# A change to a kernel

A Trainium2 kernel in raw Bass. Each change is traced through the code before it is run; then its result is given, and at the end why.

## The inputs

From the reference program:

~~~python
D_MODEL = 1024
BATCH = 1
SEQ = 256
DEPTH = 1
HEAD_DIM = 64
NSA_HEADS = 8
NSA_KV_GROUPS = 2
NSA_HPG = NSA_HEADS // NSA_KV_GROUPS
NSA_WIDTH = NSA_HEADS * HEAD_DIM
NSA_KV_COLS = NSA_KV_GROUPS * HEAD_DIM
FOX_HEADS = 8
FOX_WIDTH = FOX_HEADS * HEAD_DIM
CMP_BLOCK = 32
CMP_STRIDE = 16
CMP_HIDDEN = 256
SEL_BLOCK = 64
SEL_TOPN = 16
SEL_Q_BLOCK = 32
WINDOW = 512
Q_BLOCK = 128
N_EXPERTS = 32
TOP_K = 4
D_FF = D_MODEL
SWIGLU_LIMIT = 7.0
SWIGLU_ALPHA = 1.702
RMS_EPS = 1e-6
NEG_INF = -1e30
FORCED_SCORE = 1e9
S1 = NSA_WIDTH
S2 = S1 + 6 * NSA_KV_COLS
S3 = S2 + 3 * NSA_HEADS
S4 = S3 + 3 * FOX_WIDTH
S5 = S4 + FOX_HEADS
D_IN = S5 + 2 * D_MODEL
kernel_name = 'hybrid_nsa_fox_moe_block'
~~~

The reference program's inputs, by name, type and shape:

~~~text
x: float32 [1, 256, 1024]
g_attn: float32 [1, 1024]
w_in: float32 [1, 1024, 4896]
qn_nsa: float32 [1, 64]
kn_cmp: float32 [1, 64]
kn_sel: float32 [1, 64]
kn_win: float32 [1, 64]
pos_cmp_k: float32 [1, 32, 64]
w_ck1: float32 [1, 2048, 256]
b_ck1: float32 [1, 256]
w_ck2: float32 [1, 256, 64]
b_ck2: float32 [1, 64]
pos_cmp_v: float32 [1, 32, 64]
w_cv1: float32 [1, 2048, 256]
b_cv1: float32 [1, 256]
w_cv2: float32 [1, 256, 64]
b_cv2: float32 [1, 64]
b_nsa_gate: float32 [1, 24]
qn_fox: float32 [1, 64]
kn_fox: float32 [1, 64]
b_forget: float32 [1, 8]
w_up_nsa: float32 [1, 512, 1024]
w_up_fox: float32 [1, 512, 1024]
b_merge: float32 [1, 2048]
w_out: float32 [1, 1024, 1024]
g_mlp: float32 [1, 1024]
w_router: float32 [1, 1024, 32]
b_router: float32 [1, 32]
w_e_gate: float32 [1, 32, 1024, 1024]
b_e_gate: float32 [1, 32, 1024]
w_e_up: float32 [1, 32, 1024, 1024]
b_e_up: float32 [1, 32, 1024]
w_e_down: float32 [1, 32, 1024, 1024]
b_e_down: float32 [1, 32, 1024]
~~~

## The kernel

This version passes the check below. Parts that the changes do not touch are left out, as marked.

~~~python
from contextlib import ExitStack
import concourse.bass as bass
from concourse import mybir
ALU = mybir.AluOpType
ACT = mybir.ActivationFunctionType
F32 = mybir.dt.float32
F32R = mybir.dt.float32r
I32 = mybir.dt.int32
AX = mybir.AxisListType
P = 128
T = 256
NT = T // P
D = 1024
KD = D // P
DH = 64
DE = DH + 1
HN = 8
G = 2
HF = 8
NC = 16
CMP_BLOCK, CMP_STRIDE = 32, 16
E = 32
C = 64
ROUNDS = T // C
# ... lines 25 to 30 left out
EX_ORDER = (7, 3, 6, 4, 5, 0, 1, 2)
EX_SLOTS = len(EX_ORDER)
IN_HEADS = EX_SLOTS
STEPS = 4
# ... lines 35 to 41 left out
def build(nc, a, out):
    with ExitStack() as ctx:
        def sb(name, shape, dt=F32):
            return ctx.enter_context(nc.sbuf_tensor(name, shape, dt))
        def sem(name):
            return ctx.enter_context(nc.semaphore(name))
        banks = [ctx.enter_context(nc.psum_tensor(f"bank{i}", [P, 512], F32)) for i in range(4)]
        bank45 = ctx.enter_context(nc.psum_tensor("bank45", [P, 2, 512], F32))
        bank67 = ctx.enter_context(nc.psum_tensor("bank67", [P, 2, 512], F32))
        PJ = [banks[0], banks[1]]
        S = [banks[2], banks[3]]
        TB = [bank45[:, 0, :], bank45[:, 1, :]]
        OB = [bank67[:, 0, :], bank67[:, 1, :]]
# ... lines 55 to 57 left out
        ring = sb("ring", [P, EX_SLOTS, 4096])
        spare = sb("spare", [P, 2, 4096])
        x = sb("x", [P, NT, D])
        with ExitStack() as parts:
            oT_hi = parts.enter_context(nc.sbuf_tensor("oT_hi", [P, 4, 2, T], F32R))
        xn = sb("xn", [P, NT, D])
# ... lines 64 to 66 left out
        with ExitStack() as parts:
            parts.enter_context(nc.sbuf_tensor("expert_rows", [P, 1536], F32))
            bias_parts = parts.enter_context(nc.sbuf_tensor("bias_parts", [P, 2, 512], F32R))
        OT_PLACE = (0, 3, 1, 2)
        heads = sb("heads", [P, 7200])
# ... lines 72 to 74 left out
        work = sb("work", [P, 2304])
        vrow = rows[0:R_ALL, 3712:3712 + P]
        vcol = sb("vcol", [P, R_ALL])
        scaled = sb("scaled", [P, 21])
        w_c2 = late[:, 1024:1280].rearrange("p (v c n) -> p v c n", v=2, c=2)
        w_r = sb("w_r", [P, KD, E])
        ident = sb("ident", [P, P])
        causal = sb("causal", [P, T])
        upto = sb("upto", [P, P])
        before = upto
        ones = sb("ones", [P, P])
        own_head = sb("own_head", [P, HN])
        cmask = sb("cmask", [P, NT, NC])
        cneg = sb("cneg", [P, NT, NC])
        slot_no = sb("slot_no", [P, C])
        t_pos = sb("t_pos", [P, NT])
        small = sb("small", [P, 760])
# ... lines 92 to 98 stand in the diff
        gain_m = sb("gain_m", [P, KD])
        def tok(off, n):
            return rows[:, off:off + NT * n * DE].rearrange("p (t h d) -> p t h d", t=NT, h=n)
        o = 0
        q_tok = rows[:, o:o + NT * HN * DH].rearrange("p (t i u d) -> p t i u d", t=NT, u=G, d=DH); o += NT * HN * DH
# ... lines 104 to 126 left out
        ex_lead = [hflat_x[:, 512 * i:512 * i + 512].rearrange("p (k s) -> p k s", s=2 * C) for i in range(2)]
        ex_tail = hflat_x[:, 1024:1536].rearrange("p (k s) -> p k s", s=2 * C)
        e_g, e_sig, e_u, e_h, e_y = (hb(2560 + 512 * i) for i in range(5))
        e_hT = hb(5120).rearrange("p (k h s) -> p k h s", h=2, s=C)
        b_down = heads[0:E, 6176:7200]
# ... lines 132 to 146 left out
        gate = sm_(48, "p (t n) -> p t n", t=NT)
# ... lines 148 to 154 left out
        tot = sm_(8)
# ... lines 156 to 176 left out
        hotT = work[:, 896:1152].rearrange("p (t q) -> p t q", t=NT)
        combT = work[0:E, 1152:1408].rearrange("p (t q) -> p t q", t=NT)
        logits = work[:, 1472:1536].rearrange("p (t e) -> p t e", t=NT)
        x_in = [sem(f"x_in{t}") for t in range(NT)]
        vec_in, small_in, ebias_in, bdown_in, out_sent = map(sem, (
            "vec_in", "small_in", "ebias_in", "bdown_in", "out_sent"))
        gain_rows_in, kv_lead_in, w_c2_in, w_r_in = map(sem, ("gain_rows_in", "kv_lead_in", "w_c2_in", "w_r_in"))
        gain_turned, gain_kept = sem("gain_turned"), sem("gain_kept")
        ring_in = [sem(f"ring_in{i}") for i in range(EX_SLOTS)] + [sem("in_heads")]
        spare_in = [sem(f"spare_in{i}") for i in range(2)]
        vrow_set, pool_step, consts_made = map(sem, ("vrow_set", "pool_step", "consts_made"))
        mean_made, inv_made = sem("mean_made"), sem("inv_made")
        order_made = sem("order_made")
        v_step, a_step, v_loop_step = sem("vector_step"), sem("scalar_step"), sem("vector_loop_step")
        vec_turned, vec_kept = sem("vec_turned"), sem("vec_kept")
        xn_made, xn_turned, hT_made = sem("xn_made"), sem("xn_turned"), sem("hT_made")
        hT_hi_made, hT_lo_made = sem("hT_hi_made"), sem("hT_lo_made")
        hi_made, chunk_used = sem("hi_made"), sem("chunk_used")
        lo_made, lo_made_v = sem("low_made_by_gpsimd"), sem("low_made_by_vector")
        proj_done, proj_read_a, proj_read_v = sem("proj_done"), sem("proj_read_a"), sem("proj_read_v")
        gates_kept, gates_tanh, f_abs, f_exp, f_ln, f_neg = map(sem, (
            "gates_kept", "gates_tanh", "f_abs", "f_exp", "f_ln", "f_neg"))
        f_summed, f_placed = sem("f_summed"), sem("f_placed")
        kv_turned, blk_made, hid_done, hid_in, hid_tanh, hid_made, hid_rows, hid_turned = map(sem, (
            "kv_turned", "blk_made", "hid_done", "hid_in", "hid_tanh", "hid_made", "hid_rows", "hid_turned"))
        ck_done, ck_kept, ck_turned, ck_ready = map(sem, ("ck_done", "ck_kept", "ck_turned", "ck_ready"))
        turned, kept_a, kept_v = sem("turned"), sem("kept_a"), sem("kept_v")
        cs_done, cs_max, cs_exp, cp_made, cp_turned, cpT_made = map(sem, (
            "cs_done", "cs_max", "cs_exp", "cp_made", "cp_turned", "cpT_made"))
        s_done, s_max, p_made, p_scaled, p_turned, pT_made, o_done = map(sem, (
            "s_done", "s_max", "p_made", "p_scaled", "p_turned", "pT_made", "o_done"))
        merge_done, merge_made = sem("merge_done"), sem("merge_made")
        oT_hi_made, oT_lo_made, up_done, y_made, yT_hi_made, yT_lo_made, out_used, out_done = map(sem, (
# ... lines 210 to 217 stand in the diff
        hotw_made, hotw_turned, hotT_made = sem("hotw_made"), sem("hotw_turned"), sem("hotT_made")
        half_done = {m: sem(f"expert_{m}_half_done") for m in ("gate", "up", "down")}
        mat_done = {m: sem(f"expert_{m}_done") for m in ("gate", "up", "down")}
        g_made, sig_made, up_read, eh_made, eh_turned, ehT_made = map(sem, (
            "g_made", "sig_made", "up_read", "eh_made", "eh_turned", "ehT_made"))
        y_kept, spread_done, added, rows_added = map(sem, (
            "y_kept", "spread_done", "added", "rows_added"))
# ... lines 225 to 231 left out
        N_UNITS = N_WIDE + len(UNITS)
# ... lines 233 to 260 left out
        view, arrives, n_in = {}, {}, [0] * (EX_SLOTS + 1)
        for name, pieces, k, n in BLOCKS:
            s = slot_of[name]
            place = heads if s == IN_HEADS else ring[:, s, :]
# ... lines 265 to 269 left out
        MERGE, UP, OUT, N_PIECES = N_SPLIT, N_SPLIT + 16, N_SPLIT + 16 + KD, N_SPLIT + 16 + 2 * KD
# ... lines 271 to 285 left out
        ex_freed = [[(turned, N_UNITS)], [low_done(OUT)], [(y_made, KD)], [low_done(OUT + 3), low_done(OUT + 4)],
# ... lines 287 to 308 left out
            for w, (k, n) in split_piece(j)[0]:
                last = vec.tensor_tensor(w_lo[:, k, n], w, w_hi[:, k, n], ALU.subtract)
            last.then_inc(made, 1)
        def wait_block(eng, name):
            s, v = arrives[name]
# ... lines 314 to 323 stand in the diff
            return len(BODY) * (u + BODY[i][2]) - 2 + i
        fills = len(BODY) * STEPS // EX_SLOTS
        ex_src = {"gate": "w_e_gate", "up": "w_e_up", "down": "w_e_down"}
        def col(ap, n):
            return ap.unsqueeze(2).to_broadcast([ap.shape[0], ap.shape[1], n])
        @block.sync
        def _(sp):
            for t in range(NT):
                sp.dma_start(x[:, t, :], a["x"][0, P * t:P * t + P, :]).then_inc(x_in[t], 16)
            def load(name, pieces):
                for u, (src, c0, w) in enumerate(pieces):
                    part = slice(DH * u, DH * u + DH) if name == "up_nsa" else slice(0, P)
                    sp.dma_start(view[name][part, :, c0:c0 + w], src).then_inc(ring_in[slot_of[name]], 16)
            sp.wait_ge(vrow_set, 1)
            sp.dma_start(vrow[R_GA:R_GA + 8, :], a["g_attn"][0].rearrange("(r n) -> r n", r=8)).then_inc(gain_rows_in, 16)
            sp.dma_start(view["kv"][:, 0:4, :], w_in[:, 0:4, C_KV:C_KV + 512]).then_inc(kv_lead_in, 16)
            sp.dma_start(view["kv"][:, 4:8, :], w_in[:, 4:8, C_KV:C_KV + 512]).then_inc(ring_in[slot_of["kv"]], 16)
            load("kw", BLOCKS[1][1])
            for c0, w, name in ((B_GATE, 24, "b_nsa_gate"), (B_GATE + 24, 8, "b_forget"), (B_CK2, DH, "b_ck2"),
                                (B_CV2, DH, "b_cv2"), (B_ROUTER, E, "b_router")):
                sp.dma_start(brow[:, c0:c0 + w], a[name]).then_inc(small_in, 16)
            for r0, nr, name in ((R_GM, 8, "g_mlp"), (R_BK1, 2, "b_ck1"), (R_BV1, 2, "b_cv1"), (R_BM, 16, "b_merge")):
                sp.dma_start(vrow[r0:r0 + nr, :], a[name][0].rearrange("(r n) -> r n", r=nr)).then_inc(vec_in, 16)
            for r0, name in ((R_QN, "qn_nsa"), (R_KC, "kn_cmp"), (R_KS, "kn_sel"), (R_KW, "kn_win"),
                             (R_QF, "qn_fox"), (R_KF, "kn_fox")):
                n = G if r0 in (R_QN, R_KC, R_KS, R_KW) else 1
                sp.dma_start(vrow[r0:r0 + 1, 0:n * DH].rearrange("r (u d) -> r u d", u=n),
                             a[name].unsqueeze(1).to_broadcast([1, n, DH])).then_inc(vec_in, 16)
            for r0, name in ((R_PK, "pos_cmp_k"), (R_PV, "pos_cmp_v")):
                sp.dma_start(vrow[r0:r0 + 16, :], a[name][0].rearrange("(r u) d -> r (u d)", u=2)).then_inc(vec_in, 16)
            def load_late():
                sp.dma_start(w_c2[:, 0, :, :], a["w_ck2"][0].rearrange("(c p) n -> p c n", p=P)).then_inc(w_c2_in, 16)
                sp.dma_start(w_c2[:, 1, :, :], a["w_cv2"][0].rearrange("(c p) n -> p c n", p=P)).then_inc(w_c2_in, 16)
                sp.dma_start(w_r[:, :, :], a["w_router"][0].rearrange("(k p) n -> p k n", p=P)).then_inc(w_r_in, 16)
                sp.dma_start(gain_m[:, :].rearrange("p (h k) -> p h k", h=2),
                             a["g_mlp"][0].rearrange("(h p k) -> p h k", h=2, p=P)).then_inc(gain_in, 16)
            def source(m, h, e):
                src = a[ex_src[m]][0, bass.ds(e, 1)] if not isinstance(e, int) else a[ex_src[m]][0, e:e + 1]
                return src.rearrange("o (h p k) n -> h p (o k n)", h=2, p=P)[h]
            def load_half(m, h, e, place):
                s = EX_ORDER[place % EX_SLOTS]
# ... lines 365 to 378 stand in the diff
                else:
                    e = sp.snap(sp.to_reg(it & (E - 1)), min_val=0, max_val=E - 1)
                    e_before = sp.snap(sp.to_reg((it - 1) & (E - 1)), min_val=0, max_val=E - 1)
                    now, prev = sp.to_reg(it), sp.to_reg(it - 1)
# ... lines 383 to 399 stand in the diff
            for i, (name, pieces, k, n) in enumerate(BLOCKS):
                if name == "up_nsa":
                    load_spares()
                    expert_head(0, 1)
                if name == "cv1":
                    sp.wait_ge(squared, NT)
                elif in_ring.index(name) >= len(RING):
                    for user in freed[in_ring[in_ring.index(name) - len(RING)]]:
                        sp.wait_ge(*user)
# ... lines 409 to 412 left out
                if name == "fv":
                    for q in range(4):
                        for m, bias in enumerate(("b_e_gate", "b_e_up")):
                            sp.dma_start(e_bias[E * q:E * q + E, m, :],
                                         a[bias][0][:, 512 * (q // 2):512 * (q // 2) + 512]).then_inc(ebias_in, 16)
# ... lines 418 to 437 stand in the diff
                else:
                    sp.wait_ge(rows_added, total + total)
                sp.dma_start(out[0, P * t:P * t + P, :], x[:, t, :]).then_inc(out_sent, 16)
            sp.wait_ge(out_sent, 32)
        @block.gpsimd
        def _(pool):
            n = [0]
            def step(ins):
                n[0] += 1
                ins.then_inc(pool_step, 1)
                pool.wait_ge(pool_step, n[0])
            nc.gpsimd.memset(vrow, 1.0).then_inc(vrow_set, 1)
            step(nc.gpsimd.memset(minus_half, -0.5))
            step(nc.gpsimd.memset(ident[:, :], 0.0))
            nc.gpsimd.affine_select(out=ident[:, :], in_=ident[:, :], compare_op=ALU.not_equal, fill=1.0,
                                    base=0, pattern=[[-1, P]], channel_multiplier=1).then_inc(consts_made, 1)
            step(nc.gpsimd.memset(ones[:, :], 1.0))
            nc.gpsimd.affine_select(out=upto[:, :], in_=ones[:, :], compare_op=ALU.is_ge, fill=0.0,
                                    base=0, pattern=[[1, P]], channel_multiplier=-1)
            step(nc.gpsimd.iota(causal[:, :], pattern=[[1, T]], base=0, channel_multiplier=0,
                                allow_small_or_imprecise_dtypes=True))
            nc.gpsimd.affine_select(out=causal[:, :], in_=causal[:, :], compare_op=ALU.is_ge, fill=NEG,
                                    base=P, pattern=[[-1, T]], channel_multiplier=1)
            nc.gpsimd.iota(t_pos[:, :], pattern=[[P, NT]], base=0, channel_multiplier=1,
                           allow_small_or_imprecise_dtypes=True)
            nc.gpsimd.iota(slot_no[:, :], pattern=[[1, C]], base=0, channel_multiplier=0,
                           allow_small_or_imprecise_dtypes=True)
            nc.gpsimd.iota(round_off[:, :], pattern=[[-C, ROUNDS]], base=-1, channel_multiplier=0,
# ... lines 466 to 469 left out
            step(nc.gpsimd.affine_select(out=cmask[:, :, :], in_=cmask[:, :, :], compare_op=ALU.is_ge, fill=0.0,
                                         base=1 - CMP_BLOCK, pattern=[[P, NT], [-CMP_STRIDE, NC]], channel_multiplier=1))
            step(nc.gpsimd.iota(cneg[:, :, :], pattern=[[0, NT], [CMP_STRIDE, NC]], base=CMP_BLOCK - 1, channel_multiplier=0,
                                allow_small_or_imprecise_dtypes=True))
            nc.gpsimd.affine_select(out=cneg[:, :, :], in_=cneg[:, :, :], compare_op=ALU.is_ge, fill=NEG,
                                    base=1 - CMP_BLOCK, pattern=[[P, NT], [-CMP_STRIDE, NC]], channel_multiplier=1)
# ... lines 476 to 489 left out
            step(nc.gpsimd.affine_select(out=own_head[:, :], in_=own_head[:, :], compare_op=ALU.is_ge, fill=0.0,
                                         base=0, pattern=[[-NC, HN]], channel_multiplier=1))
            nc.gpsimd.affine_select(out=own_head[:, :], in_=own_head[:, :], compare_op=ALU.is_ge, fill=0.0,
                                    base=NC - 1, pattern=[[NC, HN]], channel_multiplier=-1)
# ... lines 494 to 510 left out
        def _(act):
            n = [0]
            def step(ins):
                n[0] += 1
                ins.then_inc(a_step, 1)
                act.wait_ge(a_step, n[0])
# ... lines 517 to 549 left out
            for i in range(12):
# ... lines 551 to 570 left out
                elif b == 1:
# ... lines 572 to 574 left out
                    if t == 1:
                        act.wait_ge(gates_kept, 2)
                        nc.scalar.activation(gate[:, :, :], gates[:, :, 0:24], ACT.Tanh, scale=0.5).then_inc(gates_tanh, 1)
# ... lines 578 to 634 left out
            act.dma_start(b_down, a["b_e_down"][0]).then_inc(bdown_in, 16)
# ... lines 636 to 661 left out
            def keep_hot(done):
                act.wait_ge(hotw_turned, done)
                nc.scalar.activation(hotT, bank45[:, 1, 0:T].rearrange("p (t q) -> p t q", t=NT), ACT.Copy).then_inc(hotT_made, 1)
            def keep_y(done):
                act.wait_ge(mat_done["down"], done)
                nc.scalar.activation(e_y, banks[3][:, :], ACT.Copy).then_inc(y_kept, 1)
            def expert(it, first):
                if not first:
                    keep_hot(it)
                    keep_y(it)
                act.wait_ge(g_made, it + 1)
                nc.scalar.activation(e_sig, e_g, ACT.Sigmoid, scale=SWISH).then_inc(sig_made, 1)
            expert(0, True)
            act.wait_ge(route_made, 1)
            total = act.value_load(total_i[0:1, 0:1], min_val=E, max_val=ROUNDS * E)
# ... lines 677 to 684 left out
        def _(dve):
            n = [0]
            def step(ins):
                n[0] += 1
                ins.then_inc(v_step, 1)
                dve.wait_ge(v_step, n[0])
            n_inv = [0]
            def inv_rms(dst, src, width):
                nc.vector.tensor_scalar(dst, src, 1.0 / width, EPS, ALU.mult, ALU.add).then_inc(mean_made, 1)
# ... lines 694 to 698 left out
            def keep_hT_tile(gain_col, bank_list, base, t):
                for j in range(2):
                    dve.wait_ge(xn_turned, base + 2 * t + j + 1)
# ... lines 702 to 729 left out
            def head_mean(i, n_heads):
# ... lines 731 to 733 left out
                nc.vector.tensor_scalar(rrq[:, 0:n_heads], ssq[:, 0:n_heads], 1.0 / DH, EPS, ALU.mult, ALU.add).then_inc(mean_made, 1)
# ... lines 735 to 791 left out
            nc.vector.tensor_copy(hid_a, S[0][:, 0:P]).then_inc(hid_rows, 1)
# ... lines 793 to 811 left out
            nc.vector.scalar_tensor_tensor(out=hflat, in0=hid_b, scalar=1.0, in1=hid_a, op0=ALU.add, op1=ALU.mult).then_inc(hid_made, 1)
            head_scale(7, 0, HF, fk_tok[:, 1, :, 0:DH])
            dve.wait_ge(f_summed, 1)
            nc.vector.tensor_tensor(before[:, :], upto[:, :], ident[:, :], ALU.subtract).then_inc(order_made, 1)
# ... lines 816 to 825 left out
            nc.vector.tensor_scalar(ck_r[0:NC, :], ck_ss[0:NC, :], 1.0 / DH, EPS, ALU.mult, ALU.add).then_inc(mean_made, 1)
# ... lines 827 to 832 left out
            nc.vector.tensor_copy(vc16, S[1][0:NC, P:2 * P]).then_inc(ck_kept, 1)
# ... lines 834 to 879 left out
            nc.vector.tensor_copy(cpT, S[1][:, 0:T].rearrange("p (t q) -> p t q", t=NT)).then_inc(cpT_made, 1)
# ... lines 881 to 883 left out
            def row_max(i, u):
# ... lines 885 to 891 left out
                nc.vector.tensor_tensor_reduce(sm[u][:, P:384], S[u][:, P:384], mask[:, :], scale, -NEG * 2,
                                               ALU.add, ALU.min, nmx[:, u, 1:2]).then_inc(s_max, 1)
# ... lines 894 to 934 left out
            for c in range(KD):
# ... lines 936 to 941 left out
                nc.vector.tensor_tensor(yT[:, c, :], yT[:, c, :], tmp_up, ALU.add).then_inc(y_made, 1)
# ... lines 943 to 957 left out
            for m in range(2):
                nc.vector.scalar_tensor_tensor(out=bias_parts[:, m, :], in0=bias_hi[:, m, :], scalar=less_hi[:, 0:1],
                                               in1=e_bias[:, m, :], op0=ALU.mult, op1=ALU.add).then_inc(bias_made, 1)
# ... lines 961 to 965 left out
            def mean_of(t):
                nc.vector.tensor_scalar(rr[:, t:t + 1], ss[:, t:t + 1], 1.0 / D, EPS, ALU.mult, ALU.add).then_inc(mean_made, 1)
# ... lines 968 to 983 left out
            dve.wait_ge(lg_done, 2)
# ... lines 985 to 995 left out
            step(nc.vector.tensor_reduce(tot[:, 0:2], above[:, :, :], AX.X, ALU.add))
            nc.vector.tensor_scalar(tot[:, 2:4], tot[:, 0:2], -1.0, float(TOPK), ALU.mult, ALU.add)
            step(nc.vector.tensor_tensor_scan(work[:, 320:384], in_tile[:, :], work[:, 256:320], 0.0, ALU.mult, ALU.add))
            step(nc.vector.tensor_tensor(count, count, col(tot[:, 2:4], E), ALU.is_le))
            step(nc.vector.tensor_tensor(count, count, equal, ALU.mult))
            nc.vector.tensor_tensor(chosen, above[:, :, :], count, ALU.add).then_inc(sel_made, 1)
            dve.wait_ge(sel_made, 1)
            dve.wait_ge(lg_exp, 1)
            step(nc.vector.tensor_tensor(comb, lg[:, :, :], chosen, ALU.mult))
            step(nc.vector.tensor_reduce(tot[:, 4:6], comb, AX.X, ALU.add))
            step(nc.vector.reciprocal(tot[:, 6:8], tot[:, 4:6]))
            nc.vector.tensor_tensor(comb, comb, col(tot[:, 6:8], E), ALU.mult).then_inc(comb_made, 1)
            dve.wait_ge(comb_made, 1)
            dve.wait_ge(pos_done, 1)
            step(nc.vector.scalar_tensor_tensor(out=above[:, :, :], in0=TB[1][:, 0:NT * E].rearrange("p (t e) -> p t e", t=NT),
                                                scalar=1.0, in1=chosen, op0=ALU.add, op1=ALU.mult))
            for t in range(NT):
                nc.vector.scalar_tensor_tensor(out=hot[:, t, :, :], in0=slot_no[:, :].unsqueeze(1).to_broadcast([P, 2, C]), scalar=1.0,
                                               in1=above[:, t, 0:2].unsqueeze(2).to_broadcast([P, 2, C]),
                                               op0=ALU.add, op1=ALU.is_equal).then_inc(hot_made, 1)
            steps = ROUNDS * E
            nc.vector.memset(route[:, steps * 4:], 0.0)
            rt = route[:, 0:steps * 4].rearrange("p (r e j) -> p r e j", r=ROUNDS, e=E)
            for t in range(NT):
                last = nc.vector.tensor_tensor(rt[:, :, :, t], above[:, t, :].unsqueeze(1).to_broadcast([P, ROUNDS, E]),
                                               col(round_off[:, :], E), ALU.add)
            for t in range(NT):
                last = nc.vector.tensor_copy(rt[:, :, :, 2 + t], comb[:, t, :].unsqueeze(1).to_broadcast([P, ROUNDS, E]))
            step(last)
            dve.wait_ge(load_counted, 1)
            step(nc.vector.tensor_reduce(tot[:, 0:1], S[1][:, 0:E], AX.X, ALU.max))
            step(nc.vector.tensor_scalar(tot[:, 1:2], tot[:, 0:1], float(C), None, ALU.is_gt))
            for r in range(2, ROUNDS):
# ... lines 1029 to 1036 stand in the diff
                    k[0] += 1
                    ins.then_inc(v_loop_step, 1)
                    dve.wait_ge(v_loop_step, it * CHAIN + k[0])
                rv = route[:, :].rearrange("p (s j) -> p s j", j=4)
                rcols = rv[:, it:it + 4, :] if isinstance(it, int) else rv[:, bass.ds(it, 4), :]
                chain(nc.vector.tensor_copy(now.rearrange("p (s j) -> p s j", j=4), rcols))
                if not first:
                    keep_hT(it)
                keep_x(it, u)
                if u % 2 == 0:
                    for t in range(NT):
                        for i in range(2):
                            j = 4 * (2 + i) + t
                            last = nc.vector.tensor_scalar(hot[:, t, i, :], slot_no[:, :], now[:, j:j + 1], None, ALU.is_equal)
                        last.then_inc(hot_made, 1)
                if not first:
                    dve.wait_ge(hotw_turned, it)
                for t in range(NT):
                    last = nc.vector.tensor_scalar(hotw[:, t, :, :], slot_no[:, :].unsqueeze(1).to_broadcast([P, 2, C]),
                                                   now[:, t:t + 1], now[:, 2 + t:3 + t], ALU.is_equal, ALU.mult)
# ... lines 1057 to 1064 stand in the diff
                    add_rows(it - 1)
                dve.wait_ge(mat_done["up"], it + 1)
                nc.vector.tensor_scalar(e_u, banks[2][:, :], LIMIT, -LIMIT, ALU.min, ALU.max).then_inc(up_read, 1)
                dve.wait_ge(up_read, it + 1)
                dve.wait_ge(g_made, it + 1)
                chain(nc.vector.scalar_tensor_tensor(out=e_u, in0=e_u, scalar=1.0, in1=e_g, op0=ALU.add, op1=ALU.mult))
                dve.wait_ge(sig_made, it + 1)
                nc.vector.tensor_tensor(e_h.rearrange("q (k p) -> q p k", k=4), e_u.rearrange("q (p k) -> q p k", k=4),
                                        e_sig.rearrange("q (p k) -> q p k", k=4), ALU.mult).then_inc(eh_made, 1)
                assert k[0] == CHAIN
            def keep_hT(done):
                dve.wait_ge(eh_turned, done)
                nc.vector.tensor_copy(e_hT, bank45[:, 0, :].rearrange("p (k h s) -> p k h s", h=2, s=C)).then_inc(ehT_made, 1)
            def next_sel(it, u):
                e1 = (it + 1) & (E - 1)
                sel = sel_cols[:, :, e1:e1 + 1] if isinstance(e1, int) else sel_cols[:, :, bass.ds(e1, 1)]
                dve.wait_ge(half_done["up"], it)
                nc.vector.tensor_copy(e_sel[:, (u + 1) % 2, :].rearrange("p (h s) -> p h s", h=2),
                                      sel.to_broadcast([P, 2, C])).then_inc(sel_ready, 1)
            def keep_x(i, u):
                if u % 2 == 0:
                    dst, c = ex_tail, 4
                else:
                    dst, c = ex_lead[((u + 1) // 2) % 2], 0
# ... lines 1089 to 1101 stand in the diff
                    dve.wait_ge(spread_done, i * 4 + j + 1)
                    ins = nc.vector.tensor_tensor(x[:, t, 512 * h:512 * h + 512], x[:, t, 512 * h:512 * h + 512],
                                                  bank67[:, j % 2, :], ALU.add)
                    ins.then_inc(added if t == 0 else rows_added, 1)
            dve.wait_ge(gain_in, 16)
            keep_x(-1, -1)
            dve.wait_ge(comb_turned, 1)
            nc.vector.tensor_copy(combT, bank45[0:E, 1, T:2 * T].rearrange("p (t q) -> p t q", t=NT)).then_inc(combT_made, 1)
            expert(0, 0, True)
            dve.wait_ge(route_made, 1)
            total = dve.value_load(total_i[0:1, 0:1], min_val=E, max_val=ROUNDS * E)
            for u in range(1, STEPS):
                expert(u, u, False)
            with dve.Fori(STEPS, total, STEPS) as base:
                for u in range(STEPS):
                    expert(base + u, u, False)
            keep_hT(total)
            add_rows(dve.value_load(total_i[0:1, 1:2], min_val=E - 1, max_val=ROUNDS * E - 1))
        @block.tensor
        def _(pe):
            mm = nc.tensor.matmul
            def turn_rows(src, t, bank_list):
                for j in range(2):
                    for k in range(4):
                        c = P * (4 * j + k)
                        last = nc.tensor.transpose(bank_list[2 * t + j][:, P * k:P * k + P], src[:, t, c:c + P], ident[:, :])
                    last.then_inc(xn_turned, 1)
            pe.wait_ge(consts_made, 1)
            for _ in range(10):
                mm(OB[0][:, 0:P], ident[:, :], ident[:, :], start=True, stop=True)
            pe.wait_ge(gain_rows_in, 16)
            nc.tensor.transpose(TB[0][:, 0:KD], vrow[0:KD, :], ident[0:KD, 0:KD]).then_inc(gain_turned, 1)
            for t in range(NT):
                pe.wait_ge(xn_made, t + 1)
                turn_rows(xn, t, [PJ[0], PJ[1], S[0], S[1]])
# ... lines 1137 to 1169 left out
            nc.tensor.transpose(TB[0][:, 0:R_ALL], vrow[:, :], ident[0:R_ALL, 0:R_ALL]).then_inc(vec_turned, 1)
# ... lines 1171 to 1195 left out
            nc.tensor.transpose(S[0][:, P:2 * P], hid_a, ident[:, :]).then_inc(hid_turned, 1)
# ... lines 1197 to 1217 left out
            mm(S[1][:, 0:P], spread[:, :], vc16, start=True, stop=True).then_inc(ck_turned, 1)
# ... lines 1219 to 1282 left out
            def scores(i):
                if i < 8:
# ... lines 1285 to 1289 left out
                    for u in range(2):
                        mm(S[u][:, P:384], qT[rows_of(u), i % 4, P:T], kT[rows_of(u), :], start=True, stop=True).then_inc(s_done, 1)
                    return
                for u in range(2):
# ... lines 1294 to 1296 left out
                    mm(S[u][:, P:384], fqT[:, h, P:T], fkT[:, h, :], start=True, stop=True).then_inc(s_done, 1)
# ... lines 1298 to 1381 left out
            def turn_sums(t, j):
                for k in range(4):
                    c = P * (4 * j + k)
                    last = nc.tensor.transpose(turned_banks[2 * t + j][:, P * k:P * k + P], x[:, t, c:c + P], ident[:, :])
# ... lines 1386 to 1398 left out
            turn_sums(1, 0)
            pe.wait_ge(w_r_in, 16)
            router(0, 0)
            pe.wait_ge(summed, 3)
            turn_sums(1, 1)
# ... lines 1404 to 1412 stand in the diff
            mm(TB[1][:, 0:E], before[:, :], chosen[:, 0, :], start=True, stop=True)
            mm(TB[1][:, E:2 * E], ones[:, :], chosen[:, 0, :], start=True, stop=False)
            mm(TB[1][:, E:2 * E], before[:, :], chosen[:, 1, :], start=False, stop=True).then_inc(pos_done, 1)
            mm(S[1][:, 0:E], ones[:, :], chosen[:, 0, :], start=True, stop=False)
            mm(S[1][:, 0:E], ones[:, :], chosen[:, 1, :], start=False, stop=True).then_inc(load_counted, 1)
            def gather(n, half, newest):
                if newest:
                    pe.wait_ge(hot_made, n)
                for k in range(4):
                    c = P * (4 * half + k)
                    for t in range(NT):
# ... lines 1424 to 1437 stand in the diff
                if h == 0 and m != "down":
                    pe.wait_ge(sel_ready, it + 1)
                    mm(bank[:, :], e_sel[:, u % 2, :], bias_parts[:, (m == "up") * 1, :], start=True, stop=False)
                for k in range(4):
                    kk = 4 * h + k
                    for half in range(2):
# ... lines 1444 to 1450 stand in the diff
                    if not (isinstance(i, int) and i == 0):
                        pe.wait_ge(rows_added, i * 2)
# ... lines 1453 to 1459 stand in the diff
            def h_of(kk):
                return e_hT[:, kk % 4, kk // 4, :]
            def turn_hot(done):
                pe.wait_ge(hotw_made, done)
                for t in range(NT):
                    last = nc.tensor.transpose(bank45[:, 1, P * t:P * t + P], hotw[:, t, :, :].rearrange("p u s -> p (u s)"), ident[:, :])
                last.then_inc(hotw_turned, 1)
            def turn_h(done):
                pe.wait_ge(eh_made, done)
# ... lines 1469 to 1481 stand in the diff
                    gather(None, 1, False)
                else:
# ... lines 1484 to 1515 stand in the diff
            pe.wait_ge(comb_made, 1)
            for t in range(NT):
                last = nc.tensor.transpose(bank45[0:E, 1, T + P * t:T + P * t + P], comb[:, t, :], ident[:, :])
            last.then_inc(comb_turned, 1)
            pe.wait_ge(bias_made, 2)
            keep_warm(2)
            expert(0, 0, True)
            pe.wait_ge(route_made, 1)
            total = pe.value_load(total_i[0:1, 0:1], min_val=E, max_val=ROUNDS * E)
# ... lines 1525 to 1533 stand in the diff
            product("down", 0, banks[3], h_of, None, total, -1)
            product("down", 1, banks[3], h_of, None, total, -1)
            scatter(last_step, 0)
            scatter(last_step, 1)
_INS = ['x', 'g_attn', 'w_in', 'qn_nsa', 'kn_cmp', 'kn_sel', 'kn_win', 'pos_cmp_k', 'w_ck1', 'b_ck1', 'w_ck2', 'b_ck2',
        'pos_cmp_v', 'w_cv1', 'b_cv1', 'w_cv2', 'b_cv2', 'b_nsa_gate', 'qn_fox', 'kn_fox', 'b_forget', 'w_up_nsa',
        'w_up_fox', 'b_merge', 'w_out', 'g_mlp', 'w_router', 'b_router', 'w_e_gate', 'b_e_gate', 'w_e_up', 'b_e_up',
        'w_e_down', 'b_e_down']
def kernel(**inputs):
    import numpy as _np
    import concourse.bacc as _bacc
# ... lines 1545 to 1556 left out
~~~

## The check

Each version is built for the chip and then run in the instruction-level simulator with its race detector on. The run must end, and the outputs must be finite and agree with the reference within bounds. A version can fail by a data race, a semaphore race, a deadlock, NaN or inf, wrong values, a read of memory that it has not written, or a refusal by the build. The simulator fills memory that was never written with NaN and refuses most reads of bytes that still belong to an earlier tile.

## Change 1, to the kernel above

~~~diff
--- before.py
+++ after.py
@@ -92,7 +92,7 @@
         route = heads[:, 5632:5632 + (ROUNDS * E + 2 * STEPS) * 4]
         in_tile = sb("in_tile", [P, NT * E])
         round_off = sb("round_off", [P, ROUNDS])
-        total_i = sb("total_i", [1, 2], I32)
+        total_i = sb("total_i", [1, 3], I32)
         e_sel = sb("e_sel", [P, 2, 2 * C], F32R)
         sel_cols = sb("sel_cols", [P, 2, E])
         less_hi = sb("less_hi", [P, 1])
@@ -210,8 +210,8 @@
             "oT_hi_made", "oT_lo_made", "up_done", "y_made", "yT_hi_made", "yT_lo_made", "out_used",
             "out_done"))
         squared, xn_ready, summed, lg_moved, lg_exp, comb_made = map(sem, ("squared", "xn_ready", "summed", "lg_moved", "lg_exp", "comb_made"))
-        lg_done, sel_made, pos_done, route_made, comb_turned, combT_made, bd_done, bd_added = map(sem, (
-            "lg_done", "sel_made", "pos_done", "route_made", "comb_turned", "combT_made", "bd_done", "bd_added"))
+        lg_done, sel_made, pos_done, route_made, comb_turned, combT_made = map(sem, (
+            "lg_done", "sel_made", "pos_done", "route_made", "comb_turned", "combT_made"))
         hot_made, gathered, ex_made = sem("hot_made"), sem("gathered"), sem("ex_made")
         bias_hi_made, bias_made, sel_ready, gain_in = map(sem, ("bias_hi_made", "bias_made", "sel_ready", "gain_in"))
         last_half, load_counted = sem("last_out_half"), sem("load_counted")
@@ -314,10 +314,7 @@
             eng.wait_ge(ring_in[s], v)
         BODY = [("gate", 0, 0), ("down", 0, 1), ("down", 1, 1), ("gate", 1, 0), ("up", 0, 0), ("up", 1, 0)]
         HEAD = [("gate", 0), ("gate", 1), ("up", 0), ("up", 1)]
-        EARLIER = [("gate", 0, 1), ("gate", 1, 1), ("up", 0, 1), ("up", 1, 1),
-                   ("gate", 0, 2), ("down", 0, 1), ("down", 1, 1), ("gate", 1, 2)]
-        SPARES = (EX_SLOTS, EX_SLOTS + 1)
-        def ex_order(m, h, u, first=False):
+        def ex_place(m, h, u, first=False):
             if first:
                 return HEAD.index((m, h))
             i = [(bm, bh) for bm, bh, _ in BODY].index((m, h))
@@ -365,14 +362,14 @@
                 sp.dma_start(ring[:, s, :], source(m, h, e)).then_inc(ring_in[s], 16)
             def load_spares():
                 for h in range(2):
-                    sp.dma_start(spare[:, h, :], source("up", h, 1)).then_inc(spare_in[h], 16)
+                    sp.dma_start(spare[:, h, :], source("gate", h, E - 1)).then_inc(spare_in[h], 16)
             def expert_head(first, end):
                 for m, h in HEAD[first:end]:
                     sp.wait_ge(vrow_set, 1)
-                    for user in ex_freed[ex_order(m, h, 0, True)]:
+                    for user in ex_freed[ex_place(m, h, 0, True)]:
                         sp.wait_ge(*user)
-                    load_half(m, h, 0, ex_order(m, h, 0, True))
-            def expert_body(base, u):
+                    load_half(m, h, 0, ex_place(m, h, 0, True))
+            def expert_body(base, u, last=False):
                 it = base + u
                 if isinstance(it, int):
                     e, e_before, now, prev = it, it - 1, it, it - 1
@@ -383,17 +380,15 @@
                 freed_by = [(half_done["up"], prev), (mat_done["up"], prev), (half_done["gate"], now),
                             (half_done["down"], prev), (mat_done["down"], prev), (mat_done["gate"], now)]
                 for i, (m, h, back) in enumerate(BODY):
-                    n = ex_order(m, h, u - back)
-                    early = isinstance(it, int)
-                    if early and n in SPARES:
+                    if last and m == "gate":
                         continue
-                    place = n if early and n < EX_SLOTS else n - len(SPARES)
-                    if early and place < EX_SLOTS:
+                    place = ex_place(m, h, u - back)
+                    first = isinstance(it, int) and it == 1
+                    if first and place < EX_SLOTS:
                         for user in ex_freed[place]:
                             sp.wait_ge(*user)
-                    elif early and place < 2 * EX_SLOTS:
-                        um, uh, times = EARLIER[place - EX_SLOTS]
-                        sp.wait_ge((half_done, mat_done)[uh][um], times)
+                    elif first and (m, h) == ("up", 0):
+                        sp.wait_ge(half_done["gate"], 1)
                     else:
                         sp.wait_ge(*freed_by[i])
                     load_half(m, h, e_before if back else e, place)
@@ -418,20 +413,23 @@
             expert_head(1, len(HEAD))
             for u in range(1, STEPS):
                 expert_body(0, u)
-            with sp.Fori(STEPS, E, STEPS) as base:
+            with sp.Fori(STEPS, E - STEPS, STEPS) as base:
                 for u in range(STEPS):
                     expert_body(base, u)
             sp.wait_ge(route_made, 1)
             total = sp.value_load(total_i[0:1, 0:1], min_val=E, max_val=ROUNDS * E)
             last_step = sp.value_load(total_i[0:1, 1:2], min_val=E - 1, max_val=ROUNDS * E - 1)
+            last_base = sp.value_load(total_i[0:1, 2:3], min_val=E - STEPS, max_val=ROUNDS * E - STEPS)
             with sp.If(total > E):
-                with sp.Fori(E, total, STEPS) as base:
+                with sp.Fori(E - STEPS, last_base, STEPS) as base:
                     for u in range(STEPS):
                         expert_body(base, u)
+            for u in range(STEPS):
+                expert_body(last_base, u, u == STEPS - 1)
             sp.wait_ge(mat_done["up"], last_step)
-            load_half("down", 0, E - 1, ex_order("down", 0, STEPS - 1) - len(SPARES))
+            load_half("down", 0, E - 1, ex_place("down", 0, STEPS - 1))
             sp.wait_ge(half_done["gate"], total)
-            load_half("down", 1, E - 1, ex_order("down", 1, STEPS - 1) - len(SPARES))
+            load_half("down", 1, E - 1, ex_place("down", 1, STEPS - 1))
             for t in range(NT):
                 if t == 0:
                     sp.wait_ge(added, total + total)
@@ -1029,8 +1027,9 @@
                 step(nc.vector.scalar_tensor_tensor(out=tot[:, 1:2], in0=tot[:, 0:1], scalar=float(C * r), in1=tot[:, 1:2],
                                                     op0=ALU.is_gt, op1=ALU.add))
             step(nc.vector.tensor_scalar(tot[:, 2:3], tot[:, 1:2], float(E), float(E), ALU.mult, ALU.add))
-            step(nc.vector.tensor_scalar(tot[:, 3:4], tot[:, 2:3], -1.0, None, ALU.add))
-            nc.vector.tensor_copy(total_i[:, :], tot[0:1, 2:4]).then_inc(route_made, 1)
+            nc.vector.tensor_scalar(tot[:, 3:4], tot[:, 2:3], -1.0, None, ALU.add)
+            step(nc.vector.tensor_scalar(tot[:, 4:5], tot[:, 2:3], -float(STEPS), None, ALU.add))
+            nc.vector.tensor_copy(total_i[:, :], tot[0:1, 2:5]).then_inc(route_made, 1)
             def expert(it, u, first):
                 k = [0]
                 def chain(ins):
@@ -1057,8 +1056,6 @@
                 last.then_inc(hotw_made, 1)
                 if not first:
                     next_sel(it, u)
-                if isinstance(it, int) and it == 2:
-                    add_biases()
                 dve.wait_ge(mat_done["gate"], it + 1)
                 nc.vector.tensor_scalar(e_g, banks[1][:, :], LIMIT, None, ALU.min).then_inc(g_made, 1)
                 if not first:
@@ -1089,13 +1086,6 @@
                 dve.wait_ge(gathered, i + 2)
                 nc.vector.tensor_tensor(dst, banks[0][:, :].rearrange("p (k s) -> p k s", s=2 * C),
                                         col(gain_m[:, c:c + 4], 2 * C), ALU.mult).then_inc(ex_made, 1)
-            def add_biases():
-                for t in range(NT):
-                    dve.wait_ge(bd_done, t + 1)
-                    for h in range(2):
-                        last = nc.vector.tensor_tensor(x[:, t, 512 * h:512 * h + 512], x[:, t, 512 * h:512 * h + 512],
-                                                       bank67[:, h, :], ALU.add)
-                    last.then_inc(bd_added, 1)
             def add_rows(i):
                 for j in range(4):
                     t, h = j // 2, j % 2
@@ -1404,9 +1394,9 @@
             router(0, 1).then_inc(lg_done, 1)
             router(1, 0)
             router(1, 1).then_inc(lg_done, 1)
-            def keep_warm(n):
+            def keep_warm(n, bank=S[0]):
                 for _ in range(n):
-                    mm(S[0][:, 0:P], ident[:, :], ones[:, :], start=True, stop=True)
+                    mm(bank[:, 0:P], ident[:, :], ones[:, :], start=True, stop=True)
             keep_warm(8)
             pe.wait_ge(sel_made, 1)
             pe.wait_ge(order_made, 1)
@@ -1424,14 +1414,12 @@
                         last = mm(banks[0][:, P * k:P * k + P], xn[:, t, c:c + P], hot[:, t, :, :].rearrange("p u s -> p (u s)"),
                                   start=(t == 0), stop=(t == NT - 1))
                 last.then_inc(gathered, 1)
-            def product(m, h, bank, lhs, it, base, u, first=False):
-                n = ex_order(m, h, u, first)
-                early = isinstance(base, int)
-                if early and n in SPARES:
+            def product(m, h, bank, lhs, it, base, u, first=False, kept=False):
+                if kept:
                     pe.wait_ge(spare_in[h], 16)
                     w = spare[:, h, :].rearrange("p (k n) -> p k n", k=4)
                 else:
-                    place = n if early and n < EX_SLOTS else n - len(SPARES)
+                    place = ex_place(m, h, u, first)
                     s, nth = EX_ORDER[place % EX_SLOTS], place // EX_SLOTS + 1
                     pe.wait_ge(ring_in[s], n_in[s] + 16 * nth + base * (16 * fills // STEPS))
                     w = ring[:, s, :].rearrange("p (k n) -> p k n", k=4)
@@ -1444,7 +1432,10 @@
                         last = mm(bank[C * half:C * half + C, :], lhs(kk), w[:, k, 512 * half:512 * half + 512],
                                   start=(kk == 0 and m == "down"), stop=(kk == KD - 1))
                 last.then_inc((half_done, mat_done)[h][m], 1)
-            def scatter(i, t):
+            def scatter(i, t, biases=False):
+                if biases and t == 0:
+                    pe.wait_ge(combT_made, 1)
+                    pe.wait_ge(bdown_in, 16)
                 if t == 0:
                     pe.wait_ge(y_kept, i + 1)
                     pe.wait_ge(hotT_made, i + 1)
@@ -1453,7 +1444,9 @@
                 for h in range(2):
                     if t == 1:
                         pe.wait_ge(added, i * 2 + h + 1)
-                    mm(bank67[:, h, :], hotT[C * h:C * h + C, t, :], e_y[C * h:C * h + C, :], start=True, stop=True).then_inc(spread_done, 1)
+                    if biases:
+                        mm(bank67[:, h, :], combT[:, t, :], b_down[:, 512 * h:512 * h + 512], start=True, stop=False)
+                    mm(bank67[:, h, :], hotT[C * h:C * h + C, t, :], e_y[C * h:C * h + C, :], start=not biases, stop=True).then_inc(spread_done, 1)
             def x_of(u):
                 c = C * (u % 2)
                 return lambda kk: (ex_lead[(u // 2) % 2][:, kk, c:c + C] if kk < 4 else ex_tail[:, kk - 4, c:c + C])
@@ -1469,13 +1462,13 @@
                 for k in range(4):
                     last = nc.tensor.transpose(bank45[:, 0, P * k:P * k + P], e_h[:, P * k:P * k + P], ident[:, :])
                 last.then_inc(eh_turned, 1)
-            def expert(base, u, first=False):
+            def expert(base, u, first=False, last=False):
                 it = base + u
                 if u % 2 == 0:
                     pe.wait_ge(ex_made, it + 1)
                 if not first:
                     pe.wait_ge(g_made, it)
-                product("gate", 0, banks[1], x_of(u), it, base, u, first)
+                product("gate", 0, banks[1], x_of(u), it, base, u, first, last)
                 if not first:
                     turn_h(it)
                 if u % 2 == 0:
@@ -1484,32 +1477,18 @@
                     gather(it + 3, 0, True)
                 if not first:
                     turn_hot(it)
-                    if isinstance(it, int) and it == 2:
-                        bias_rows()
                     pe.wait_ge(ehT_made, it)
                     product("down", 0, banks[3], h_of, it - 1, base, u - 1)
                     product("down", 1, banks[3], h_of, it - 1, base, u - 1)
                 if u % 2 == 0:
                     pe.wait_ge(ex_made, it + 2)
-                product("gate", 1, banks[1], x_of(u), it, base, u, first)
+                product("gate", 1, banks[1], x_of(u), it, base, u, first, last)
                 if not first:
-                    if isinstance(it, int) and it == 2:
-                        pe.wait_ge(bd_added, NT)
-                    scatter(it - 1, 0)
+                    scatter(it - 1, 0, isinstance(it, int) and it == 3)
                 product("up", 0, banks[2], x_of(u), it, base, u, first)
                 if not first:
-                    scatter(it - 1, 1)
+                    scatter(it - 1, 1, isinstance(it, int) and it == 3)
                 product("up", 1, banks[2], x_of(u), it, base, u, first)
-            def bias_rows():
-                pe.wait_ge(combT_made, 1)
-                pe.wait_ge(bdown_in, 16)
-                pe.wait_ge(rows_added, 2)
-                for t in range(NT):
-                    if t:
-                        pe.wait_ge(bd_added, t)
-                    for h in range(2):
-                        last = mm(bank67[:, h, :], combT[:, t, :], b_down[:, 512 * h:512 * h + 512], start=True, stop=True)
-                    last.then_inc(bd_done, 1)
             pe.wait_ge(xn_ready, 1)
             keep_warm(3)
             gather(2, 0, True)
@@ -1525,9 +1504,14 @@
             last_step = pe.value_load(total_i[0:1, 1:2], min_val=E - 1, max_val=ROUNDS * E - 1)
             for u in range(1, STEPS):
                 expert(0, u)
-            with pe.Fori(STEPS, total, STEPS) as base:
+            last_base = pe.value_load(total_i[0:1, 2:3], min_val=E - STEPS, max_val=ROUNDS * E - STEPS)
+            with pe.Fori(STEPS, last_base, STEPS) as base:
                 for u in range(STEPS):
                     expert(base, u)
+            for u in range(STEPS):
+                expert(last_base, u, False, u == STEPS - 1)
+            pe.wait_ge(g_made, total)
+            keep_warm(10, banks[1])
             turn_h(total)
             turn_hot(total)
             pe.wait_ge(ehT_made, total)
~~~

### Trace

1. The diff, hunk by hunk.
 - `total_i` grows from `[1, 2]` to `[1, 3]` I32.
 - Semaphores `bd_done`, `bd_added` go.
 - `EARLIER` and `SPARES` go; `ex_order` becomes `ex_place`.
 - `load_spares` fills `spare` with gate halves of expert E-1 = 31 instead of up halves of expert 1.
 - `expert_body` takes `last`, skips gate loads then, and has new first-trip waits.
 - sync's loops become STEPS..E-STEPS, then E-STEPS..last_base under If, then four peeled steps.
 - Vector makes `tot[:, 4:5]` and copies three columns; `add_biases` goes.
 - Tensor: `keep_warm` takes a bank, `product` takes `kept`, `scatter` takes `biases`, `bias_rows` goes, the last four steps are peeled, and warm matmuls go into `banks[1]`.

2. Route values. `tot[:, 2:3]` = 32·r = total, column 3 = total-1, column 4 = total-4. Column 3's instruction lost its `step`, column 4's kept it. Does the copy `total_i <- tot[0:1, 2:5]` read column 3 too early? `step` waits for column 4's completion on `v_step`. Vector's queue is strict FIFO by the Trainium skill's PSUM page, and column 4 is issued after column 3; the passing code has the same pairing, `tot[:, 2:4]` unstepped before a stepped scan. `tot = sm_(8)`, so column 4 exists; its earlier contents (`tot[:, 4:6]`) were consumed behind `comb_made`. The copy is one partition, three columns, matching `[1, 3]`. Closed.

3. Ranges. For total = 32, last_base = 28; for 128 it is 124. `min_val=E - STEPS` = 28 and `max_val=124` match. All readers follow `route_made`, on sync and on tensor.

4. Ring positions. `ex_place` ends in `len(BODY) * (u + BODY[i][2]) - 2 + i`, called with u less `back`. For u=1: gate0 4, down0 (u=0, back 1) 5, down1 6, gate1 7, up0 8, up1 9. HEAD holds 0..3. So expert 1's up halves now use the ring, as second uses of slots `EX_ORDER[0]`, `[1]`. Each step adds six loads, and four steps add 24 = 3·8, so `fills` = 3 and every slot gains 48 per base step of four. Tensor's wait is `base * (16 * 3 // 4)` = 12·base: at base 4, 48. Consistent, since u=3's last position is 6·4-2+5-... computed as 4+12+5 = 21, and base 4, u=0 gives gate0 at -2+24 = 22. Gate0 at u=0, base=4 evaluates to place -2, with `-2 // 8 + 1` = 0 and slot index 6, plus 48: count 48, the third fill, place 22 = 2·8+6. Agrees.

5. First-trip frees, it = 1. Places 4..7 wait on `ex_freed[4..7]`. Place 8 (up 0) reuses place 0's slot, which held HEAD gate 0 of expert 0: `half_done["gate"]` ≥ 1 frees it. Place 9 (up 1) reuses place 1, gate 1 of expert 0: `freed_by[5]` = `(mat_done["gate"], now)` = 1. Correct.

6. it = 2: gate0 at 10 reuses place 2 (up 0 of expert 0): `half_done["up"]` ≥ prev = 1, correct. down0 of 1 at 11 reuses place 3 (up 1 of 0): `mat_done["up"]` 1. down1 at 12 reuses place 4 (gate 0 of 1): `half_done["gate"]` ≥ 2. gate1 at 13 reuses 5 (down 0 of 0): `half_done["down"]` ≥ 1. up0 at 14 reuses 6 (down 1 of 0): `mat_done["down"]` 1. up1 at 15 reuses 7 (gate 1 of 1): `mat_done["gate"]` 2. All six fit, and the pattern shifts by six per step, so a middle trip such as it = 20 frees the same way.

7. Do the loads' order and tensor's use order block each other? For it = 1 sync issues gate0, down0(0), down1(0), gate1, up0, up1. Tensor consumes gate0, down0, down1, gate1, up0, up1. Up0's wait on `half_done["gate"]` 1 is met by expert 0 alone. No cycle. In steady state a down1 load at it waits for gate0 of it, loaded before it in order.

8. The last step, u = 3, last=True. Gate loads are skipped, so slots lose one fill each. Positions for base = last_base, u=3: gate0 16, down0 17, down1 18, gate1 19, up0 20, up1 21; the final downs at `ex_place("down", h, 3)` are -2+6·4+1 = 23 and 24. Place 16 is index 0, 19 is index 3: slots 7 and 4 miss their third fill of that round. Place 24 (down 1) is index 0 again, the slot of skipped place 16. What does tensor expect? `product("down", 1, banks[3], h_of, None, total, -1)` computes `ex_place("down", 1, -1)` = -2-6+6+2 = 0, nth = 1, base = total: `n_in + 16 + 12·total`. Slot 7's fills: places 0, 8, 16, 24... in whole numbering, one per eight. Without skipping, the fill at place 6·total is number 6·total/8 + 1, that is 16 + 12·total. With place 16 of the last base skipped, the slot has received one fill fewer, so the semaphore would peak at `n_in + 12·total`.

9. Could something make up that increment? `load_half` increments only `ring_in[s]` once by 16, and `load_spares` goes to `spare_in`. Place 19 is slot index 3, and its next use would be place 27, past the end, so only slot 7 matters. The final down 0 at place 23 is index 7; tensor: `ex_place("down", 0, -1)` = -1, slot index 7, nth = 0, met by an unskipped slot.

10. Checking that the skip is really absent from the old count on the sync side: `if last and m == "gate": continue` precedes `load_half`, and lines 365 onward print `then_inc(ring_in[s], 16)` as the sole increment. Is place 24's index 0 certain? `BODY` index of ("down", 1) is 2, and its `back` is 1. The return is 6·(u + 1) - 2 + 2 = 6·(u+1): u = 3 gives 24, u = -1 gives 0. Confirmed. `n_in` is fixed by earlier fills of the slot; the old wait formula 16·nth + base·12 was exact with two SPARES subtracted, where the omitted pieces were subtracted from every later position.

11. Before that, does the data side of the last step hold? Tensor's u=3 `kept` gate reads `spare`, loaded with expert 31; total-1 is always expert 31 modulo 32. The `up` loads at 20 and 21 wait on `mat_done["down"]` prev and `mat_done["gate"]` now, the latter met by the kept product. Slot index 0 is free for the final down 1 by `half_done["gate"]` ≥ total.

12. Remaining places. Scatter with `biases` at it = 3 waits `combT_made` and `bdown_in`, and accumulates with start=True then start=False into the same bank, one group per h; fine. `hotT` at partitions 64..127 with K=64 after `b_down` at K=32 is row tiling within one bank: combT on partitions 0..31 and hotT on 64..127 are different row tiles, which the skill's PSUM page warns about for one bank. Whether that is flagged, the printed lines do not decide. `keep_warm(10, banks[1])` follows `g_made` ≥ total, after Vector read that bank; closed.

13. Forecast. Step 8 is met on every schedule: the tensor engine's final down 1 wait asks slot 7's semaphore for 16 more than sync ever posts. `scatter` and sync's `out` waits then never complete, so the run should stop without ending. The row-tile matter in step 12 is only possible and comes second.

Verdict before the run: it deadlocks (chance of passing: 6 in 100).

### Result

The version deadlocked.

~~~text
DeadlockException: Deadlock detected!
simulate(): machine quiescent with 39 timeline(s) still parked — deadlock:
  core 0 I-1375: parked on SemWait { wait: SyncWait { sync_type: semaphore, id: 222, ant_name: Some("expert_down_done"), wait_mode: sem_ge_reg, wait_value: None, wait_reg: Some("Activation_tmp_load_total_i_1306") }, receive_overhead_ns: 8 }
  core 0 I-2452: parked on SemWait { wait: SyncWait { sync_type: semaphore, id: 230, ant_name: Some("spread_done"), wait_mode: sem_ge_reg, wait_value: None, wait_reg: Some("DVE_tmp_2449") }, receive_overhead_ns: 7 }
  core 0 I-5339: parked on SemWait { wait: SyncWait { sync_type: semaphore, id: 120, ant_name: Some("ring_in7"), wait_mode: sem_ge_reg, wait_value: None, wait_reg: Some("PE_tmp_5336") }, receive_overhead_ns: 29 }
[cut]
~~~

## Why change 1 failed

Another version passed the same check. Against the failing version (the hunks that bear on the fault; 3 others are left out):

~~~diff
--- before.py
+++ after.py
@@ -1414,14 +1415,14 @@
                         last = mm(banks[0][:, P * k:P * k + P], xn[:, t, c:c + P], hot[:, t, :, :].rearrange("p u s -> p (u s)"),
                                   start=(t == 0), stop=(t == NT - 1))
                 last.then_inc(gathered, 1)
-            def product(m, h, bank, lhs, it, base, u, first=False, kept=False):
+            def product(m, h, bank, lhs, it, base, u, first=False, kept=False, left_out=0):
                 if kept:
                     pe.wait_ge(spare_in[h], 16)
                     w = spare[:, h, :].rearrange("p (k n) -> p k n", k=4)
                 else:
                     place = ex_place(m, h, u, first)
                     s, nth = EX_ORDER[place % EX_SLOTS], place // EX_SLOTS + 1
-                    pe.wait_ge(ring_in[s], n_in[s] + 16 * nth + base * (16 * fills // STEPS))
+                    pe.wait_ge(ring_in[s], n_in[s] + 16 * (nth - left_out) + base * (16 * fills // STEPS))
                     w = ring[:, s, :].rearrange("p (k n) -> p k n", k=4)
                 if h == 0 and m != "down":
                     pe.wait_ge(sel_ready, it + 1)
@@ -1516,7 +1518,7 @@
             turn_hot(total)
             pe.wait_ge(ehT_made, total)
             product("down", 0, banks[3], h_of, None, total, -1)
-            product("down", 1, banks[3], h_of, None, total, -1)
+            product("down", 1, banks[3], h_of, None, total, -1, left_out=1)
             scatter(last_step, 0)
             scatter(last_step, 1)
 _INS = ['x', 'g_attn', 'w_in', 'qn_nsa', 'kn_cmp', 'kn_sel', 'kn_win', 'pos_cmp_k', 'w_ck1', 'b_ck1', 'w_ck2', 'b_ck2',
~~~

The message parks the tensor engine (`PE_tmp_5336`) on `ring_in7`. Slot 7 is `EX_ORDER[0]`, and the wait on it that the repair lowers is in the last `product("down", 1, banks[3], h_of, None, total, -1)`. There `ex_place` gives 6·0 - 2 + 2 = 0, so `nth` is 1 and the wait asks `n_in` + 16 + 12·total.

On sync, `if last and m == "gate": continue` drops gate 0 at place 6·3 - 2 = 16 of the last base, which is index 0 again. The final down 1 is place 24, also index 0. With total 32 that place is 6·28 + 24 = 192, the 25th fill of slot 7 by count. With one skipped, only 24 arrive: 384 above `n_in`, against 400 awaited. The down product is never issued, so `expert_down_done` on Activation and `spread_done` on Vector stay short, as the message shows.

`left_out` in `16 * (nth - left_out)` and `left_out=1` on that call remove the fault. This is a cure: the lowered wait equals the count after the final load itself. The repair's three other hunks are left out above as not bearing on the fault.

The rule comes from the code: a wait above the sum of all increments cannot end. A chip would hang too (not run).

The trace in hindsight. The forecast was right, by the true cause; steps 8 to 10 decided it, with `n_in` computed in left-out lines.

Step 7: "waits for gate0 of it" is false; `(half_done["gate"], now)` asks a count of it, met by expert it-1. Step 11: "the latter met by the kept product" is false; `now` is total-1, met by the gate product before it, while the kept one raises the count to total. Step 12: "hotT on 64..127" holds for h = 1 alone; h = 0 uses 0..63.

No printed hunk of the passing version touches step 12's row-tile doubt: the failing run got past it = 3 with no error over it, and the chip is not run.

To carry over. When a load is skipped in a ring whose waits count fills by position, recount every later use of that slot, down to the last wait after the loop, against the increments really sent.
